# A change to a kernel

A Trainium2 kernel in raw Bass. Each change is traced through the code before it is run; then its result is given, and at the end why.

## The inputs

From the reference program:

~~~python
D_MODEL = 1024
BATCH = 1
SEQ = 256
DEPTH = 2
N_MIXERS = 4
GROUP_WIDTH = D_MODEL // N_MIXERS
HEADS = 4
HEAD_DIM = GROUP_WIDTH // HEADS
CONV_WIDTH = 3
SGU_CHUNK = 128
GLA_KEY_DIM = HEAD_DIM // 2
GLA_GATE_RANK = 16
GLA_GATE_NORMALIZER = 16.0
LA_CHUNK = 16
D_FF = 2816
N_EXPERTS = 8
TOP_K = 2
D_FF_EXPERT = 3584
N_MOD = 6
N_DENSE_LAYERS = (DEPTH + 1) // 2
N_MOE_LAYERS = DEPTH // 2
EPS = 1e-6
PROJ_SIZES = (
    GROUP_WIDTH, GROUP_WIDTH, GROUP_WIDTH,
    GROUP_WIDTH, GROUP_WIDTH,
    HEADS * GLA_KEY_DIM, HEADS * GLA_KEY_DIM, GROUP_WIDTH,
    GLA_GATE_RANK, GROUP_WIDTH,
    GROUP_WIDTH, GROUP_WIDTH, GROUP_WIDTH, GROUP_WIDTH,
)
IN_PROJ_WIDTH = sum(PROJ_SIZES)
N_EVEN = (DEPTH + 1) // 2
N_ODD = DEPTH // 2
RMS_EPS = 1e-6
GDN_HEADS = 4
GDN_DK = 128
GDN_DV = 128
GDN_QK_W = GDN_HEADS * GDN_DK
GDN_V_W = GDN_HEADS * GDN_DV
GDN_CONV = 4
GDN_CHUNK = 64
POOL_WINDOWS = (2, 4, 8, 16)
POOL_GROUPS = len(POOL_WINDOWS)
POOL_GROUP_W = 128
ATT_DH = 128
def setup_inputs(seed=0):
    out = dict(first_inputs(seed))
    for name, value in second_inputs(seed + 1).items():
        if name != "x":
            out[name + "_2"] = value
    return out
def setup_inputs(seed=0):
    import zlib
    import numpy as np
    out = dict(_drawn_inputs(seed))
    spreads = {}
    factors = {'norm_mix_g': 2.978,
     'norm_ffn_g': 3.814,
     'final_norm_g': 2.713,
     'sgu_norm_g': 8.0,
     'sgu_b': 8.0,
     'gla_b_gate': 6.918,
     'gla_norm_g': 8.0,
     'hgrn_lower_bounds': 5.284,
     'hgrn_norm_g': 8.0,
     'ada_b_2': 3.76,
     'norm_mix_2': 8.0,
     'norm_ffn_2': 6.972,
     'gdn_norm_2': 8.0,
     'pool_scale_2': 2.834,
     'att_q_norm_2': 8.0,
     'att_k_norm_2': 21.583,
     'ffn_conv_b_2': 26.535}
    for name, (base, spread) in spreads.items():
        noise = np.random.default_rng([zlib.crc32(name.encode()), seed]).standard_normal(out[name].shape)
        drawn = base * np.exp(spread * noise) if base else spread * noise
        out[name] = jnp.asarray(drawn.astype(out[name].dtype))
    for name, factor in factors.items():
        out[name] = (out[name] * factor).astype(out[name].dtype)
    return out
~~~

## The kernel

This version passes the check below. Parts that the changes do not touch are left out, as marked.

~~~python
from contextlib import ExitStack
import concourse.bass as bass
import numpy as np
from concourse import mybir
F32 = mybir.dt.float32
ALU = mybir.AluOpType
ACT = mybir.ActivationFunctionType
AX = mybir.AxisListType.X
P = 128
D = 1024
KD = D // P
T = 256
# ... lines 13 to 15 left out
COLS = 256
# ... lines 17 to 19 left out
MOD_LEAD = 2 * KD * P // COLS
MOD_GROUP = 3
# ... lines 22 to 43 left out
class Steps:
    def __init__(self, sem, names):
        self.sem, self.names, self.count = sem, names.split(), 0
    def step(self, name):
        assert self.names[self.count % len(self.names)] == name, (name, self.names[self.count % len(self.names)])
        self.count += 1
        return self.sem, 1
    def at(self, name, use):
        return self.sem, use * len(self.names) + self.names.index(name) + 1
# ... lines 53 to 58 left out
def stream_plan(plan):
# ... lines 60 to 64 left out
    for n, kind in enumerate(plan):
# ... lines 66 to 71 left out
        if n == 0:
            put("mod_rest", MOD_SLOTS - MOD_LEAD)
# ... lines 74 to 76 left out
    for n in range(len(plan)):
        put(f"mod{n}", MOD_SLOTS if n else MOD_LEAD)
# ... lines 79 to 117 left out
def build_program(nc, x_in, params_in, consts_in, stream_in, out, plan=PLAN):
# ... lines 119 to 123 left out
    with ExitStack() as ctx:
        def sb(name, shape):
            return ctx.enter_context(nc.sbuf_tensor(name, shape, F32))
        def sem(name):
            return ctx.enter_context(nc.semaphore(name))
        def steps(name, names):
            return Steps(sem(name), names)
# ... lines 131 to 207 left out
        column, partition = take(P), take(1)
        most = take(1)
        moe_n = taken[0]
        comb_b = take(EXPERTS * NT * P).rearrange("p (e t m) -> p e t m", e=EXPERTS, t=NT)
        spot_b = take(EXPERTS * NT * P).rearrange("p (e t m) -> p e t m", e=EXPERTS, t=NT)
        h_tok = yT[:, :, :].rearrange("p k t -> p (k t)").rearrange("p (t d) -> p t d", t=NT)
        gathered_h = pflat[:, 0:KD * P].rearrange("p (k m) -> p k m", k=KD)
        expert_out = pflat[:, 1024:2048]
        pick = pflat[:, 2048:2048 + NT * P].rearrange("p (t m) -> p t m", t=NT)
        put_back = pflat[:, 2304:2304 + T]
        taken[0] = 0
        qkv = take(12 * T).rearrange("p (n t) -> p n t", n=12)
        l2 = take(8 * T)
        ab = take(NT * 8).rearrange("p (t e) -> p t e", t=NT)
        abt = take(NT * 8).rearrange("p (t e) -> p t e", t=NT)
        beta, gdec, anex, gccol, egc, kdf, bege = take(8), take(8), take(4), take(8), take(8), take(8), take(8)
        spread = take(2 * 8 * P).rearrange("p (a n m) -> p a n m", a=2, n=8)
        dec = take(8 * P)
        decs = take(8 * P)
        egrow = take(4 * P)
        qg = take(4 * P)
        kb = take(8 * P).rearrange("p (t n) -> p t n", t=NT)
        LT = take(8 * P).rearrange("p (t n) -> p t n", t=NT)
        PT = take(8 * P).rearrange("p (t n) -> p t n", t=NT)
        vb = take(8 * P)
        kbe, kdec = take(4 * P), take(4 * P)
        poolb = [ff_hid[:, :, :], pflat[:, 5120:6144].rearrange("p (n t) -> p n t", n=4)]
        X = pflat[:, 0:1024].rearrange("p (t n) -> p t n", t=NT)
        XT = pflat[:, 1024:2048].rearrange("p (t n) -> p t n", t=NT)
        Y = pflat[:, 2048:3072].rearrange("p (t n) -> p t n", t=NT)
        poolx = pflat[:, 4096:5120].rearrange("p (n t) -> p n t", n=4)
        MT = ff_silu[:, :, :].rearrange("p a t -> p (a t)").rearrange("p (t n) -> p t n", t=NT)
        vnew = l2[:, 0:1024].rearrange("p (t n) -> p t n", t=NT)
        wTn, S1 = l2[:, 1024:1536], l2[:, 1536:2048]
        zsilu = ff_mid[:, :, :].rearrange("p a t -> p (a t)")
        gosq = spread[:, 0, :, :].rearrange("p n m -> p (n m)")
        gorn = spread[:, 1, :, :].rearrange("p n m -> p (n m)")
        used.append(taken[0])
        taken[0] = 0
        qraw = take(2 * 512).rearrange("p (a n) -> p a n", a=2)
        qsq = take(2 * 512).rearrange("p (a n) -> p a n", a=2)
        qrn = take(2 * 512).rearrange("p (a n) -> p a n", a=2)
        qk = pflat[:, 0:6144].rearrange("p (b a g h t) -> p b a g h t", b=2, a=2, g=3, h=2)
        vtok = take(2 * 3 * 512).rearrange("p (b g t d) -> p b g t d", b=2, g=3, t=2)
        logit = take(2 * 768).rearrange("p (a n) -> p a n", a=2)
        prob = take(2 * 768).rearrange("p (a n) -> p a n", a=2)
        probT = take(2 * 768).rearrange("p (a n m) -> p a n m", a=2, n=6)
        top_q, neg_q, sum_q, inv_q = take(16), take(16), take(16), take(16)
        qgain = take(1)
        mod_at = work_n - MOD_SLOTS * COLS - MOD_GROUP * SLOT
        mod_ring = work[:, mod_at:mod_at + MOD_GROUP * SLOT].rearrange("p (s k n) -> p s k n", s=MOD_GROUP, k=KD)
        mod_acc = work[:, work_n - MOD_SLOTS * COLS:work_n].rearrange("p (s n) -> p s n", s=MOD_SLOTS)
        lead_ring = work[:, 0:MOD_LEAD * SLOT].rearrange("p (s k n) -> p s k n", s=MOD_LEAD, k=KD)
        lead_acc = pflat[:, 0:MOD_LEAD * COLS].rearrange("p (s n) -> p s n", s=MOD_LEAD)
        assert mod_at >= moe_n, (mod_at, moe_n)
        weights_here = [sem(f"weights_here{i}") for i in range(RING)]
        weights_used = sem("weights_used")
        x_here, params_here, consts_here, stored = sem("x_here"), sem("params_here"), sem("consts_here"), sem("stored")
        cond_act = steps("cond_act", "cond")
        mod_here = sem("mod_here")
        mod_part = sem("mod_part")
        mod_lead_pe, mod_rest_pe = steps("mod_lead_pe", "s"), steps("mod_rest_pe", "s")
        mod_lead, mod_rest = steps("mod_lead", "m"), steps("mod_rest", "m")
        x_vec = steps("x_vec", "x")
        norm_act = steps("norm_act", "squares root")
        norm_pe = steps("norm_pe", "sum")
        norm_vec = steps("norm_vec", "gain rstd " + " ".join(f"s{k}" for k in range(KD)))
        shift_act = steps("shift_act", " ".join(f"h{k}" for k in range(KD)))
        proj_act = steps("proj_act", "p")
        ffn_half = sem("ffn_half")
        ffn_mid = sem("ffn_mid")
        ffn_silu = sem("ffn_silu")
        ffn_hid = sem("ffn_hid")
        ffn_conv = sem("ffn_conv")
        zero_pool = steps("zero_pool", "zero")
        lb_vec = steps("lb_vec", "max d sum inv lb om")
        lb_act = steps("lb_act", "exp")
        glow_pe = steps("glow_pe", "glow z")
        gla_act = steps("gla_act", "glow t1 ln exps gate")
        gla_vec = steps("gla_vec", "z abs min run dist ku")
        hgrn_act = steps("hgrn_act", "e lnf exps gate")
        hgrn_vec = steps("hgrn_vec", "add sig f key run dist ku")
        v_pool = steps("v_pool", "vg0 vg1 vh0 vh1")
        la_pe = steps("la_pe", " ".join(f"{n}{m}" for m in "gh" for n in ("tr", "sa", "sb", "u0", "u1", "o", "ms")))
        la_act = steps("la_act", " ".join(f"{n}{m}" for m in "gh" for n in ("ku", "osq", "root")))
        la_vec = steps("la_vec", " ".join(f"{n}{m}" for m in "gh" for n in (
            ["sa", "sb"] + [f"st{c}" for c in range(1, NCH)] + ["rn", "on", "y"])))
        sgu_pool = steps("sgu_pool", "w")
        sgu_act = steps("sgu_act", "sq root")
        sgu_vec = steps("sgu_vec", "sum mu d rs vn mix y")
        sgu_pe = steps("sgu_pe", "mix")
        conv_vec = steps("conv_vec", "cv c0 c1 c2 y")
        moe_pe = steps("moe_pe", "logits turned spots rows")
        moe_act = steps("moe_act", "turned exp rows")
        moe_vec = steps("moe_vec", "copy max neg " + " ".join(f"gt{t} eq{t} low{t} sum{t} rk{t}" for t in range(NT)) +
                        " sel pick den inv w spots spot most flag spread")
        again_here = [sem(f"again_here{i}") for i in range(RING)]
        passes = []
        for r, (here, used) in enumerate(((weights_here, weights_used), (again_here, sem("again_used")))):
            passes.append(dict(
                here=here, used=used,
                lower=steps(f"moe_lower{r}", "s"),
                picks=sem(f"moe_picks{r}"),
                backs=sem(f"moe_backs{r}"),
                gathered=sem(f"moe_gathered{r}"),
                tokens=sem(f"moe_tokens{r}"),
                silu=sem(f"moe_silu{r}"),
                hid=sem(f"moe_hid{r}"),
                turned=sem(f"moe_turned{r}"),
                hid_t=sem(f"moe_hid_t{r}"),
                outs=sem(f"moe_outs{r}"),
                scattered=sem(f"moe_scattered{r}"),
                added=sem(f"moe_added{r}")))
        gdn_pe = steps("gdn_pe", "ab gc grows l2 brows kk0 kk1 tr " +
                       " ".join(f"{s}{l}{t}" for l in range(LEVELS) for s in "yz" for t in range(NT)) +
                       " v0 w s1 v1 o ms pool")
        gdn_act = steps("gdn_act", "e ln dec silu_qk sq silu_v l2root vb " +
                        " ".join(f"y{l}{t}" for l in range(LEVELS) for t in range(NT)) +
                        " vn0 w S1 vn1 osq root zs pool")
        gdn_vec = steps("gdn_vec", "ab adt aabs b1 b2 sp g spread gcc dd dm a0 a1 a2 a3 b0 b4 b5 b6 l2i qkn kb0 kb1 qg "
# ... lines 328 to 351 left out
        def chunks_of(kind):
            return 0 if kind == "first1" else DENSE_CHUNKS
        tiles_before, total = [], 0
        for kind in plan:
            tiles_before.append(total)
            total += 2 * chunks_of(kind)
        mid_before, total = [], 0
        for kind in plan:
            mid_before.append(total)
            total += 2 * chunks_of(kind) if kind in ("even", "odd") else 0
        conv_before = [2 * DENSE_CHUNKS * sum(k in ("even", "odd") for k in plan[:n]) for n in range(len(plan))]
        proj_before = [sum({"first0": 12, "first1": 12, "even": 10, "odd": 0}[k] for k in plan[:n])
                       for n in range(len(plan))]
        def mod_columns(layer, what):
            a = layer * MODS + what * KD
            return mod[:, a:a + KD]
        def slots_before(m):
            return MOD_LEAD + (m - 1) * MOD_SLOTS if m else 0
        def cond_of(m):
            return cond[:, 0 if plan[m].startswith("first") else 1, :]
        norms = []
        for n, kind in enumerate(plan):
            norms += [(n, 0), (n, 1)] + ([(n, 2)] if kind == "first1" else [])
        def x_ready(u):
            if norms[u - 1][1] == 2:
                return norm_vec.at("s7", u - 1)
            return x_vec.at("x", u - 1 - sum(which == 2 for _, which in norms[:u]))
        def norm_gain(n, which):
            kind, layer = plan[n], LAYER[plan[n]]
            if which == 2:
                return param("final_norm_g")
            if kind.startswith("first"):
                return param(("norm_mix_g", "norm_ffn_g")[which], layer, 2)
            return param(("norm_mix_2", "norm_ffn_2")[which], {"even": 0, "odd": 1}[kind], 2)
        moe_first = place[f"ffn{plan.index('first1')}"] if "first1" in plan else 0
        EXPERT_SLOTS = 3 * EXPERT_CHUNKS
        EXPERT_ROUNDS = EXPERT_SLOTS // RING
        def each_expert(eng, visit):
            visit(0)
            with eng.Fori(1, EXPERTS - 1) as e:
                visit(e)
            visit(EXPERTS - 1)
        def expert_chunks(eng, step):
            step(0, 0, 0)
            step(0, 1, 1)
            with eng.Fori(1, EXPERT_CHUNKS // 2 - 1) as i:
                step(i, 0, None)
                step(i, 1, None)
            step(EXPERT_CHUNKS // 2 - 1, 0, EXPERT_CHUNKS - 2)
            step(EXPERT_CHUNKS // 2 - 1, 1, EXPERT_CHUNKS - 1)
        def is_first(e, c=0):
            return isinstance(e, int) and e == 0 and c in (0, 1)
        def is_last(e, c=EXPERT_CHUNKS - 1):
            return isinstance(e, int) and e == EXPERTS - 1 and c == EXPERT_CHUNKS - 1
        def more_tokens(eng):
            eng.wait_ge(*moe_vec.at("flag", 0))
            return eng.value_load(flag[0:1, 0:1], min_val=0, max_val=1) > 0
# ... lines 409 to 414 stand in the diff
                hi = max(lo, end // RING * RING)
                for n in list(range(first, lo)):
                    if n >= RING:
                        sp.wait_ge(weights_used, n - RING + 1)
                    sp.dma_start(ring[:, n % RING, :], stream_in[n]).then_inc(weights_here[n % RING], 16)
                if hi > lo:
                    with sp.Fori(lo // RING, hi // RING) as i:
                        for r in range(RING):
                            sp.wait_ge(weights_used, (i - 1) * RING + r + 1)
                            sp.dma_start(ring[:, r, :],
                                         stream_in[bass.ds(i * RING + r, 1)].rearrange("a p n -> p (a n)"))\
                              .then_inc(weights_here[r], 16)
                for n in range(hi, end):
                    sp.wait_ge(weights_used, n - RING + 1)
                    sp.dma_start(ring[:, n % RING, :], stream_in[n]).then_inc(weights_here[n % RING], 16)
            if "first1" in plan:
                moe_end = moe_first + 3 * MOE_CHUNKS
                load(0, moe_end)
                with sp.If(more_tokens(sp)):
                    sp.wait_ge(weights_used, moe_end)
                    for n in range(RING):
                        sp.dma_start(ring[:, (moe_first + n) % RING, :], stream_in[moe_first + n])\
                          .then_inc(again_here[(moe_first + n) % RING], 16)
                    with sp.Fori(1, 3 * MOE_CHUNKS // RING) as i:
                        for r in range(RING):
                            sp.wait_ge(passes[1]["used"], (i - 1) * RING + r + 1)
                            sp.dma_start(ring[:, (moe_first + r) % RING, :],
                                         stream_in[bass.ds(i * RING + (moe_first + r), 1)]
                                         .rearrange("a p n -> p (a n)"))\
                              .then_inc(again_here[(moe_first + r) % RING], 16)
                    sp.wait_ge(passes[1]["used"], 3 * MOE_CHUNKS)
                load(moe_end, total_slots)
            else:
                load(0, total_slots)
            sp.wait_ge(*x_ready(len(norms)))
            sp.dma_start(out, xT[:, :, :]).then_inc(stored, 16)
            sp.wait_ge(stored, 16)
        @block.gpsimd
        def _(pool):
            def first_mixers(l):
                n = firsts[l]
                if l == 0:
                    pool.wait_ge(consts_here, 16)
                    pool.wait_ge(params_here, 16)
                if n:
                    pool.wait_ge(*mod_rest.at("m", n))
                else:
                    pool.wait_ge(mod_part, MOD_LEAD * KD)
                for buf in (gq, gqe, hq, hqe):
                    last = pool.memset(buf, 0.0)
                last.then_inc(*zero_pool.step("zero"))
                pool.tensor_tensor(sgu_w, param("sgu_w", LAYER[plan[firsts[l]]], 2).rearrange("p (h t) -> p h t", h=HEADS),
                                   const("upto").unsqueeze(1).to_broadcast([P, HEADS, P]), ALU.mult)\
                    .then_inc(*sgu_pool.step("w"))
                for m, slot in (("g", AV), ("h", HI)):
                    if m == "g":
                        pool.wait_ge(*proj_act.at("p", proj_before[n] + 11))
                    for tt in range(NT):
                        if m == "g" and tt == 0:
                            pass
                        elif tt == 1:
                            pool.wait_ge(*la_pe.at("u0" + m, l))
                        else:
                            pool.wait_ge(*la_pe.at("u1g", l))
                        pool.tensor_tensor(
                            v_chunks.rearrange("p (c v) -> p c v", c=8),
                            proj[:, slot, tt, :].unsqueeze(1).to_broadcast([P, 8, T]),
                            const("chunk_of").unsqueeze(2).to_broadcast([P, 8, T]), ALU.mult)\
                            .then_inc(*v_pool.step(f"v{m}{tt}"))
            def even_mixers(n):
                pool.wait_ge(*proj_act.at("p", proj_before[n] + 9))
                src = poolx
                for j in range(4):
                    d, lag = poolb[j % 2], 2 ** j
                    if j:
                        pool.wait_ge(*gdn_pool.at(f"w{lag}", 0))
                    pool.tensor_copy(d[:, j:4, 0:lag], src[:, j:4, 0:lag])
                    pool.tensor_tensor(d[:, j:4, lag:T], src[:, j:4, lag:T], src[:, j:4, 0:T - lag], ALU.add)\
                        .then_inc(*gdn_pool.step(f"w{2 * lag}"))
                    src = d
                pool.wait_ge(*gdn_pool.at("w16", 0))
                counts = const("per_count").rearrange("p (g t) -> p g t", g=4)
                for g in range(4):
                    d = poolb[g % 2][:, g, :]
                    last = pool.tensor_tensor(d, d, counts[:, g, :], ALU.mult)
                last.then_inc(*gdn_pool.step("count"))
                pool.wait_ge(*gdn_pool.at("count", 0))
                for g in range(4):
                    d = poolb[g % 2][:, g, :]
                    last = pool.tensor_tensor(d, d, poolx[:, g, :], ALU.subtract)
                last.then_inc(*gdn_pool.step("less"))
                pool.wait_ge(*gdn_vec.at("b6", 0))
                for buf in (X, XT):
                    last = pool.tensor_copy(buf.rearrange("p t (h n) -> p (t h) n", h=HEADS),
                                            const("ident").unsqueeze(1).to_broadcast([P, 8, P]))
                last.then_inc(*gdn_pool.step("ident"))
            for n, kind in enumerate(plan):
                if kind.startswith("first"):
                    first_mixers(firsts.index(n))
                elif kind == "even":
                    even_mixers(n)
        @block.scalar
        def _(act):
            act.dma_start(params[:, :], params_in).then_inc(params_here, 16)
            for s in range(MOD_LEAD):
                act.dma_start(lead_ring[:, s, :, :].rearrange("p k n -> p (k n)"), stream_in[place["mod0"] + s])\
                   .then_inc(mod_here, 16)
            act.dma_start(xT[:, :, :], x_in).then_inc(x_here, 16)
            act.dma_start(consts[:, :], consts_in).then_inc(consts_here, 16)
            act.wait_ge(params_here, 16)
            act.activation(cond[:, 0, :], param("c"), ACT.Silu)
            act.activation(cond[:, 1, :], param("c_2"), ACT.Silu).then_inc(*cond_act.step("cond"))
            act.wait_ge(*lb_vec.at("d", 0))
            act.activation(lbw[:, 1:3, :], lbw[:, 1:3, :], ACT.Exp).then_inc(*lb_act.step("exp"))
            def norm(n, which):
                u = norms.index((n, which))
                if u == 0:
                    act.wait_ge(x_here, 16)
                else:
                    act.wait_ge(*x_ready(u))
                act.activation(yT[:, :, :], xT[:, :, :], ACT.Square).then_inc(*norm_act.step("squares"))
                act.wait_ge(*norm_pe.at("sum", u))
                act.activation(rstd[:, :], bank(4, 0, T), ACT.Sqrt, bias=EPS, scale=1.0 / D)\
                   .then_inc(*norm_act.step("root"))
                if which == 2:
                    return
                shift = mod_columns(n, 3 * which)
                for k in range(KD):
                    act.wait_ge(*norm_vec.at(f"s{k}", u))
                    act.activation(hT[:, k, :], yT[:, k, :], ACT.Identity, bias=shift[:, k:k + 1])\
                       .then_inc(*shift_act.step(f"h{k}"))
            def load_modulation(m, group):
                act.wait_ge(mod_part, group * (MOD_GROUP * KD) + slots_before(m) * KD)
                for s in range(MOD_GROUP):
                    act.dma_start(mod_ring[:, s, :, :].rearrange("p k n -> p (k n)"),
                                  stream_in[bass.ds(group * MOD_GROUP + (place[f"mod{m}"] + s), 1)]
                                  .rearrange("a p n -> p (a n)")).then_inc(mod_here, 16)
            def evacuate(n, slots):
                for s in slots:
                    act.wait_ge(weights_used, place[f"in{n}"] + s + 1)
                    act.activation(proj[:, s, :, :], bank(s % 4).rearrange("p (a t) -> p a t", a=2), ACT.Copy)\
                       .then_inc(*proj_act.step("p"))
            def exps(l, steps_act, steps_vec, decay, dist, run, e, scale):
                act.wait_ge(*steps_vec.at("dist", l))
                act.activation(e[:, 0, :], dist[:, 0, :], ACT.Exp, scale=scale)
                act.activation(e[:, 1, :], dist[:, 0, :], ACT.Exp, scale=-scale)
                act.activation(e[:, 2, :], dist[:, 1, :], ACT.Exp, scale=scale)
                act.activation(e[:, 3, :], run, ACT.Exp, scale=scale)
                act.activation(decay, run.rearrange("p (c i) -> p c i", i=LA)[:, :, LA - 1], ACT.Exp, scale=scale)\
                   .then_inc(*steps_act.step("exps"))
            def first_mixers(l):
                n = firsts[l]
                act.wait_ge(*glow_pe.at("glow", l))
                act.activation(glow[0:16, :], bank(4, 0, T)[0:16, :], ACT.Copy).then_inc(*gla_act.step("glow"))
                evacuate(n, [HF])
                act.wait_ge(*gla_vec.at("abs", l))
                act.activation(gt, gt, ACT.Exp, scale=-1.0).then_inc(*gla_act.step("t1"))
                act.wait_ge(*proj_act.at("p", proj_before[n] + HF))
                act.activation(hz, proj[:, HF, :, :].rearrange("p a t -> p (a t)"), ACT.Exp, scale=-1.0)\
                   .then_inc(*hgrn_act.step("e"))
                act.wait_ge(*gla_act.at("t1", l))
                act.activation(gt, gt, ACT.Ln, bias=1.0).then_inc(*gla_act.step("ln"))
                exps(l, gla_act, gla_vec, gdecay, gd, gb, ge, 1.0 / 16.0)
                evacuate(n, [HQ])
                act.wait_ge(*hgrn_vec.at("key", l))
                act.activation(hz, hf, ACT.Ln).then_inc(*hgrn_act.step("lnf"))
                evacuate(n, [HI, AQK])
# ... lines 582 to 806 left out
        def _(pe):
# ... lines 808 to 827 left out
            def modulate(count):
                for _ in range(min(count, MOD_SLOTS - MOD_LEAD - mod_done[0])):
# ... lines 830 to 852 left out
            def la(l, m, between):
# ... lines 854 to 880 left out
                for tt in range(NT):
# ... lines 882 to 884 left out
                    for b in range(4):
                        if m == "g":
                            last = mm(bank(b), ku_tok[:, tt * P:tt * P + P], v_chunks[:, b * 512:b * 512 + 512])
                        else:
                            f, half = b // 2, b % 2
                            v = v_chunks.rearrange("p (c v) -> p c v", c=8)[:, 4 * half:4 * half + 4, f * P:f * P + P]
# ... lines 891 to 896 left out
                for half in range(2):
                    for vt in range(2):
                        h = 2 * vt + half
                        for tt in range(NT):
                            a = vt * T + tt * P
                            mm(bank(5, a, a + P)[64 * half:64 * half + 64, :], proj[:, slot, tt, h * 64:h * 64 + 64],
                               scores[:, tt, h * P:h * P + P], vt == 0 and tt == 0, False)
                        for c in range(1, NCH):
                            a = vt * T + c * LA
                            rq = qe[:, h, c * LA:c * LA + LA] if m == "g" else qe[:, vt, half, c * LA:c * LA + LA]
                            last = mm(bank(5, a, a + LA)[64 * half:64 * half + 64, :], st[:, c, h * 64:h * 64 + 64],
# ... lines 908 to 912 left out
            def first_mixers(l):
# ... lines 914 to 925 left out
                for half in range(2):
                    for vt in range(2):
                        h = 2 * vt + half
                        for tt in range(NT):
                            a = vt * T + tt * P
                            last = mm(bank(6, a, a + P)[64 * half:64 * half + 64, :], vn[:, tt, h * 64:h * 64 + 64],
# ... lines 932 to 1130 left out
            def experts(r):
# ... lines 1132 to 1150 left out
                def up(half, s, e, i, u):
                    w = slot_here(s + half, e, i).rearrange("p (k n) -> p k n", k=4)
                    for k in range(4):
                        last = mm(bank(2 + u), gathered_h[:, 4 * half + k, :], w[:, k, :], half == 0 and k == 0,
                                  half == 1 and k == 3)
                    last.then_inc(m["used"], 1)
                def scatter(e, half):
                    if half == 0:
# ... lines 1159 to 1164 left out
                    for q in range(4):
                        d = 4 * half + q
# ... lines 1167 to 1238 left out
                up(0)
                for c in range(2):
                    up(c + 1)
                    down(c)
                with pe.Fori(0, (chunks - 1) // 2 - 1) as i:
                    for c in (2, 3):
                        up(c + 1, i)
                        down(c, i)
                for c in range(2 * ((chunks - 1) // 2), chunks - 1):
                    up(c + 1)
                    down(c)
                down(chunks - 1, final=True)
            pe.wait_ge(consts_here, 16)
            pe.wait_ge(params_here, 16)
            pe.wait_ge(mod_part, MOD_LEAD * KD)
            sum_modulation(5, lead_acc, 0, MOD_LEAD).then_inc(*mod_lead_pe.step("s"))
            for n, kind in enumerate(plan):
                if n:
                    pe.wait_ge(mod_part, slots_before(n + 1) * KD)
                    if plan[n - 1] == "first1":
                        pe.wait_ge(*x_ready(norms.index((n - 1, 2))))
                    sum_modulation(5, mod_acc, 0, MOD_LEAD).then_inc(*mod_lead_pe.step("s"))
                norm(n, 0)
                if n:
                    sum_modulation(7, mod_acc, MOD_LEAD, MOD_SLOTS).then_inc(*mod_rest_pe.step("s"))
                if kind.startswith("first"):
                    first_mixers(firsts.index(n))
                elif kind == "even":
                    even_mixers(n)
                else:
                    odd_mixers(n)
                out_product(n)
                norm(n, 1)
                if kind == "first1":
                    router(n)
                    experts(0)
                    with pe.If(more_tokens(pe)):
                        experts(1)
                    norm(n, 2)
                else:
                    feed_forward(n, kind)
        @block.vector
        def _(dve):
            def tt(o, a, b, op):
                return dve.tensor_tensor(o, a, b, op)
            def ts(o, a, s1, s2, op0, op1):
                return dve.tensor_scalar(o, a, s1, s2, op0, op1)
            def stt(o, a, s, b, op0, op1):
                return dve.scalar_tensor_tensor(o, a, s, b, op0, op1)
            def accumulate(m, slots, accs, ks, parts):
                for k in ks:
                    for s, (w, acc) in enumerate(zip(slots, accs)):
                        if k == 0:
                            last = ts(acc, w[:, 0, :], cond_of(m)[:, 0:1], None, ALU.mult, ALU.bypass)
                        else:
                            dve.wait_ge(mod_part, parts + ((k - 1) * len(slots) + s + 1))
                            last = stt(acc, w[:, k, :], cond_of(m)[:, k:k + 1], acc, ALU.mult, ALU.add)
                        last.then_inc(mod_part, 1)
            def mod_parts(m, group, ks):
                if ks[0] == 0:
                    dve.wait_ge(mod_here, group * (16 * MOD_GROUP) + 16 * (slots_before(m) + MOD_GROUP))
                accumulate(m, [mod_ring[:, s, :, :] for s in range(MOD_GROUP)],
                           [mod_acc[:, bass.ds(group * MOD_GROUP + s, 1), :].rearrange("p a n -> p (a n)")
                            for s in range(MOD_GROUP)],
                           ks, group * (MOD_GROUP * KD) + slots_before(m) * KD)
            def modulation_lead(m):
                a = m * MODS
                dve.wait_ge(*mod_lead_pe.at("s", m))
                tt(mod[:, a:a + 2 * KD], bank(5, 0, 2 * KD), param("b_mod")[:, a:a + 2 * KD], ALU.add)\
                    .then_inc(*mod_lead.step("m"))
            def modulation_rest(m):
                a, b = m * MODS + 2 * KD, (m + 1) * MODS
                if m:
                    dve.wait_ge(*mod_rest_pe.at("s", m - 1))
                else:
                    dve.wait_ge(weights_used, place["mod_rest"] + MOD_SLOTS - MOD_LEAD)
                tt(mod[:, a:b], bank(7, 0, b - a), param("b_mod")[:, a:b], ALU.add).then_inc(*mod_rest.step("m"))
            def norm(n, which):
                u = norms.index((n, which))
                if which < 2:
                    dve.wait_ge(*(mod_rest if which else mod_lead).at("m", n))
                    if u:
                        dve.wait_ge(*norm_vec.at("s7", u - 1))
                    last = stt(gain[:, :], mod_columns(n, 3 * which + 1), 1.0, norm_gain(n, which), ALU.add, ALU.mult)
                else:
                    dve.wait_ge(*norm_vec.at("s7", u - 1))
                    last = dve.tensor_copy(gain[:, :], norm_gain(n, which))
                last.then_inc(*norm_vec.step("gain"))
                dve.wait_ge(*norm_act.at("root", u))
                dve.reciprocal(rstd[:, :], rstd[:, :]).then_inc(*norm_vec.step("rstd"))
                dve.wait_ge(*norm_vec.at("rstd", u))
                for k in range(KD):
                    o = xT if which == 2 else yT
                    stt(o[:, k, :], xT[:, k, :], gain[:, k:k + 1], rstd[:, :], ALU.mult, ALU.mult)\
                        .then_inc(*norm_vec.step(f"s{k}"))
            def lower_bounds():
                raw = param("hgrn_lower_bounds").rearrange("p (l f) -> p l f", l=2)
                tt(lbw[:, 0, :], raw[:, 0, :], raw[:, 1, :], ALU.max).then_inc(*lb_vec.step("max"))
                dve.wait_ge(*lb_vec.at("max", 0))
                tt(lbw[:, 1, :], raw[:, 0, :], lbw[:, 0, :], ALU.subtract)
                tt(lbw[:, 2, :], raw[:, 1, :], lbw[:, 0, :], ALU.subtract).then_inc(*lb_vec.step("d"))
                dve.wait_ge(*lb_act.at("exp", 0))
                tt(lbw[:, 3, :], lbw[:, 1, :], lbw[:, 2, :], ALU.add).then_inc(*lb_vec.step("sum"))
                dve.wait_ge(*lb_vec.at("sum", 0))
                dve.reciprocal(lbw[:, 4, :], lbw[:, 3, :]).then_inc(*lb_vec.step("inv"))
                dve.wait_ge(*lb_vec.at("inv", 0))
                dve.memset(lbs[:, 0, 0, :], 0.0)
                dve.memset(lbs[:, 0, 1, :], 1.0)
                tt(lbs[:, 1, 0, :], lbw[:, 2, :], lbw[:, 4, :], ALU.mult).then_inc(*lb_vec.step("lb"))
                dve.wait_ge(*lb_vec.at("lb", 0))
                ts(lbs[:, 1, 1, :], lbs[:, 1, 0, :], -1.0, 1.0, ALU.mult, ALU.add).then_inc(*lb_vec.step("om"))
                dve.wait_ge(*lb_vec.at("om", 0))
            def running(vec, l, run, log, dist, w):
                dve.tensor_tensor_scan(run, const("restart")[:, 0:w], log, 0.0, ALU.mult, ALU.add)\
                   .then_inc(*vec.step("run"))
                dve.wait_ge(*vec.at("run", l))
                c = run.rearrange("p (c i) -> p c i", i=LA)
                d = [dist[:, a, :].rearrange("p (c i) -> p c i", i=LA) for a in range(2)]
                shape = [P, w // LA, LA]
                tt(d[0], c, c[:, :, LA // 2:LA // 2 + 1].to_broadcast(shape), ALU.subtract)
                tt(d[1], c[:, :, LA - 1:LA].to_broadcast(shape), c, ALU.subtract).then_inc(*vec.step("dist"))
# ... lines 1360 to 1521 left out
            def experts(r):
# ... lines 1523 to 1536 left out
                def add(e, half):
                    dve.wait_ge(m["scattered"], 2 * e + (1 + half))
                    for q in range(4):
                        d = 4 * half + q
# ... lines 1541 to 1573 left out
            def even_mixers(n):
# ... lines 1575 to 1592 left out
                stt(th(gdec), abt[:, :, 4:8], 0.0, abt[:, :, 0:4], ALU.max, ALU.add).then_inc(*v.step("sp"))
                after("sp")
# ... lines 1595 to 1713 left out
            def out_update(n):
                g = mod_columns(n, 2)
                dve.wait_ge(*mod_rest.at("m", n))
                for s in range(4):
                    dve.wait_ge(weights_used, place[f"out{n}"] + s + 1)
                    for t in range(2):
                        d = 2 * s + t
                        last = stt(xT[:, d, :], bank(s, t * T, t * T + T), g[:, d:d + 1], xT[:, d, :],
                                   ALU.mult, ALU.add)
                last.then_inc(*x_vec.step("x"))
            def feed_forward(n, kind):
                base, first, chunks = tiles_before[n], place[f"ffn{n}"], chunks_of(kind)
                convolved = kind in ("even", "odd")
                def visit(c, odd):
                    late = not isinstance(c, int) or c >= 2
                    def up_here(j):
                        if j == 0:
                            dve.wait_ge(ffn_half, base // 2 + c + 1)
                        else:
                            dve.wait_ge(weights_used, ff_slot(first, c) + 2)
                    if convolved:
                        layer = LAYER[kind]
                        wa = param_at["ffn_conv_w_2"][0] + layer * FF_TILES * 3
                        ba = param_at["ffn_conv_b_2"][0] + layer * FF_TILES
                        def col(a, per, extra=0):
                            return params[:, bass.ds(c * (2 * per) + (a + extra), 1)]
                        for back in range(3):
                            if back:
                                dve.wait_ge(ffn_conv, conv_before[n] + 2 * c + back)
                            for j in range(2):
                                b = 2 * odd + j
                                if back == 0:
                                    up_here(j)
                                    if late:
                                        dve.wait_ge(ffn_silu, base + 2 * c + j - 3)
                                    last = ts(ff_mid[:, b, :], bank(4 + b, 0, T), col(wa, 3, 3 * j + 2),
                                              col(ba, 1, j), ALU.mult, ALU.add)
                                else:
                                    last = stt(ff_mid[:, b, back:T], bank(4 + b, 0, T - back),
                                               col(wa, 3, 3 * j + 2 - back), ff_mid[:, b, back:T], ALU.mult, ALU.add)
                                if back == 2:
                                    last.then_inc(ffn_mid, 1)
                            if back < 2:
                                last.then_inc(ffn_conv, 1)
                    for j in range(2):
                        b = 2 * odd + j
                        dve.wait_ge(ffn_silu, base + 2 * c + j + 1)
                        if late:
                            dve.wait_ge(weights_used, first + 3 * c - 1)
                        tt(ff_hid[:, b, :], bank(4 + b, T, 2 * T), ff_silu[:, b, :], ALU.mult).then_inc(ffn_hid, 1)
                    if n + 1 < len(plan) and not isinstance(c, int):
                        mod_parts(n + 1, c - 2, range(KD))
                each_chunk(dve, chunks, visit)
                g = mod_columns(n, 5)
                dve.wait_ge(weights_used, first + 3 * chunks)
                for d in range(KD):
                    last = stt(xT[:, d, :], bank(d // 2, d % 2 * T, d % 2 * T + T), g[:, d:d + 1], xT[:, d, :],
# ... lines 1771 to 1787 stand in the diff
                    first_mixers(firsts.index(n))
                    if n == 0:
                        modulation_rest(0)
                elif kind == "even":
                    even_mixers(n)
                else:
                    odd_mixers(n)
                out_update(n)
                norm(n, 1)
                if kind == "first1":
                    router(n)
                    experts(0)
                    with dve.If(more_tokens(dve)):
                        experts(1)
                    dve.wait_ge(passes[0]["added"], 2 * EXPERTS)
                    dve.tensor_copy(den, top).then_inc(*x_vec.step("x"))
                    norm(n, 2)
                else:
                    feed_forward(n, kind)
def column_slots(w, first=0, last=None):
    w = w[:, first:last]
    return w.reshape(KD, P, w.shape[1] // COLS, COLS).transpose(2, 1, 0, 3).reshape(-1, P, SLOT)
def row_slots(w):
    return w.reshape(w.shape[0] // COLS, 2, P, D).transpose(0, 2, 1, 3).reshape(-1, P, SLOT)
def columns(v):
    return np.asarray(v).reshape(-1, P).T
def lay_stream(a, plan):
    place = stream_plan(plan)
    stream = np.empty((place["all"], P, SLOT), np.float32)
    def put(at, slots):
        stream[at:at + len(slots)] = slots
    mods = {"first0": ("w_ada", 0), "first1": ("w_ada", 1), "even": ("ada_w_2", 0), "odd": ("ada_w_2", 1)}
    at_mod = [np.asarray(a[mods[k][0]][mods[k][1]]) for k in plan]
    lead = column_slots(at_mod[0])
    put(place["mod0"], lead[:MOD_LEAD])
    put(place["mod_rest"], lead[MOD_LEAD:])
    for n, kind in enumerate(plan):
        if n:
            put(place[f"mod{n}"], column_slots(at_mod[n]))
        at = place[f"in{n}"]
        layer = 1 if kind in ("first1", "odd") else 0
        if kind.startswith("first"):
            w = a["w_in"][layer]
            for s in range(12):
                put(at + s, column_slots(w, COLUMN_OF[s], COLUMN_OF[s] + COLS))
            put(place[f"out{n}"], column_slots(a["w_out"][layer]))
        elif kind == "even":
            w = a["ev_w_in_2"][0]
            put(at, column_slots(w, 0, 2048))
            put(at + 8, column_slots(w, 2056, 2568))
            put(place[f"out{n}"], column_slots(a["ev_w_out_2"][0]))
        else:
            w = a["od_w_in_2"][0]
            for hp in range(ATT_HEADS // 2):
                for s in range(9):
                    c = s * D + hp * COLS
# ... lines 1844 to 1919 left out
~~~

## The check

Each version is built for the chip and then run in the instruction-level simulator with its race detector on. The run must end, and the outputs must be finite and agree with the reference within bounds. A version can fail by a data race, a semaphore race, a deadlock, NaN or inf, wrong values, a read of memory that it has not written, or a refusal by the build. The simulator fills memory that was never written with NaN and refuses most reads of bytes that still belong to an earlier tile.

## Change 1, to the kernel above

~~~diff
--- before.py
+++ after.py
@@ -409,6 +409,7 @@
         block = ctx.enter_context(nc.Block())
         @block.sync
         def _(sp):
+            sp.wait_ge(mod_here, 16 * (MOD_LEAD // 2))
             def load(first, end):
                 lo = min(end, -(-first // RING) * RING)
                 lo = max(lo, min(RING, end))
@@ -1771,17 +1772,18 @@
                                ALU.mult, ALU.add)
                 last.then_inc(*x_vec.step("x"))
             dve.wait_ge(params_here, 16)
-            dve.wait_ge(consts_here, 16)
             lower_bounds()
             dve.wait_ge(*cond_act.at("cond", 0))
-            for half in range(2):
-                group = range(half * MOD_LEAD // 2, (half + 1) * MOD_LEAD // 2)
+            for start in range(0, MOD_LEAD, 2):
+                group = range(start, start + 2)
                 dve.wait_ge(mod_here, 16 * (group[-1] + 1))
                 accumulate(0, [lead_ring[:, s, :, :] for s in group], [lead_acc[:, s, :] for s in group], range(KD),
                            group[0] * KD)
             for n, kind in enumerate(plan):
                 modulation_lead(n)
                 norm(n, 0)
+                if n == 0:
+                    dve.wait_ge(consts_here, 16)
                 if n:
                     modulation_rest(n)
                 if kind.startswith("first"):
~~~

### Trace

1. Hunks in order.
 - Hunk 1: SP gets a first instruction `sp.wait_ge(mod_here, 16 * (MOD_LEAD // 2))`. It touches semaphore `mod_here` only.
 - Hunk 2a: `dve.wait_ge(consts_here, 16)` leaves its place before `lower_bounds()`.
 - Hunk 2b: the lead accumulation goes from two groups of four slots to groups of two. It touches `lead_ring`, `lead_acc`, `mod_here`, `mod_part`.
 - Hunk 2c: the `consts_here` wait returns after `norm(0, 0)`, under `if n == 0`.

2. Constants. `MOD_LEAD = 2 * KD * P // COLS` = 2·8·128/256 = 8. The SP wait is therefore for 64.

3. Hunk 1: can SP block for ever? The scalar stream opens with `act.dma_start(params...)`, then eight `lead_ring` DMAs, each `.then_inc(mod_here, 16)`. No wait stands before them, so `mod_here` reaches 128 without help from SP. Those DMAs read `stream_in` directly, not `ring`. SP passes at 64 and goes on to `load`. Its later waits on `weights_used` keep their numbers. SP reads no byte of `lead_ring`, so which DMAs supplied the 64 makes no difference to its data. PE waits longer on `weights_here`, but the release depends only on the scalar queue. No cycle arises here.

4. Hunk 2b, group bounds. `range(0, 8, 2)` gives starts 0, 2, 4, 6 and groups {0,1}, {2,3}, {4,5}, {6,7}. Waits are 16·(group[-1]+1) = 32, 64, 96, 128. Every slot from 0 to 7 is visited once, and the last wait equals the eight DMAs' total, so it can be met.

5. Do the `mod_part` counts still agree? `parts` = group[0]·8 = 0, 16, 32, 48. Each group issues 8·2 = 16 increments, so each base equals the count of increments before that group.
 - First trip, start 0: k=0 writes acc 0 and acc 1, increments 1 and 2. At k=1, s=0 waits for 0+0+0+1 = 1, the write of acc 0. At s=1 it waits for 2, the write of acc 1.
 - Middle, start 4, k=3, s=1: the wait is 32 + (2·2+1+1) = 38. Within the group, the operation k=2, s=1 is number 6, so it is increment 38. Right.
 - Last, start 6, k=7, s=1: the wait is 48 + 12+2 = 62, the increment of k=6, s=1. The operation itself gives 64.
 The read-after-write distance is now two instructions instead of four, but each accumulation waits for its own producer's completion increment. The Trainium skill's VectorE page warns that the drain alone does not make a same-engine read safe; the explicit `dve.wait_ge(mod_part, ...)` supplies what it asks. `mod_part` is incremented only by DVE in the printed lines, on a strict FIFO engine.

6. Consumers of the total: PE, gpsimd `first_mixers` and `load_modulation(1, 0)` wait for 64 = `MOD_LEAD * KD` or `slots_before(1) * KD`. The total of 4·16 = 64 is kept. For m=1, `mod_here` is awaited at 48·group + 16·(8+3), also unchanged.

7. Could the wait at 32 be met by the wrong DMAs? Eight DMAs share `mod_here`, and the Trainium skill's DMA page says that an intermediate multiple of 16 can be reached by partial counts of a later DMA. On silicon that concern is real at 32, 64 and 96; it already existed at 64 before the change. All eight come from one scalar queue with the same shape, and the version accepted by the race detector contained an intermediate wait on exactly these increments. Intermediate thresholds gain two places, not a new kind of ordering. This remains the residual risk rather than a finding.

8. Hunks 2a and 2c: who on DVE reads `consts` before the new wait? `lower_bounds` reads `param("hgrn_lower_bounds")`, `lbw`, `lbs`. `accumulate` reads `cond` and `lead_ring`. `modulation_lead(0)` reads bank 5 and `b_mod`. `norm(0, 0)` reads `mod`, `norm_gain`, `rstd`, `xT`. None calls `const`. `params_here` is still awaited first. The first printed const read is `const("restart")` in `running`, reached from `first_mixers(0)`, after the moved wait.

9. Does `norm(0, 0)` need that wait indirectly? Its `rstd` comes through `norm_act` root, behind `norm_pe` sum; PE has its own `pe.wait_ge(consts_here, 16)`. `xT` is covered by scalar's `x_here` wait before `squares`. The consts DMA is issued before any scalar wait, so the DVE wait ends.

10. Operands keep their form: `[P, 256]` slices with a `[P, 1]` scalar, all SBUF. Weighing: counts close, the moved wait still precedes its readers, and SP depends on unconditional DMAs. The riskiest access is the DVE read of slots 0 and 1 after `mod_here` 32; `dve.wait_ge(mod_here, 16 * (group[-1] + 1))` covers it in the queue order that the check has accepted. A pass is forecast, with a semaphore finding at that wait the main alternative.

Verdict before the run: it passes the check (chance of passing: 91 in 100).

### Result

The version failed with a semaphore race.

~~~text
SemaphoreRace: DVE (I-7234) waits for semaphore $112 mod_here >= 32, which can be met by Activation (I-377) (incremented it to 16), Activation (I-378) (incremented it to 32) and also by Activation (I-383) (incremented it to 112), Activation (I-384) (incremented it to 128): on hardware the wait may pass after either.
~~~

## Trying a fix

DVE's first lead wait counts two increments, I-377 to 16 and I-378 to 32. I-383 and I-384, reaching 112 and 128, are slots 6 and 7 on the same semaphore, ordered after neither the wait nor both counted DMAs, since engines are not ordered. Step 7 raised this risk but dismissed it from the accepted wait at 64. That wait followed `dve.wait_ge(consts_here, 16)`, and `consts` is queued behind all eight slots; its full count likely placed every slot increment before the wait. Moving it in hunk 2 exposed the fault. SP's new wait for 64 has the same slip. Each pair needs its own semaphore, awaited in full at 32. Restoring the constants wait would undo the move and leave SP exposed. `mod_parts` must then drop `MOD_LEAD` from its count.

~~~diff
--- before.py
+++ after.py
@@ -266,4 +266,5 @@
         cond_act = steps("cond_act", "cond")
         mod_here = sem("mod_here")
+        lead_here = [sem(f"lead_here{i}") for i in range(MOD_LEAD // 2)]
         mod_part = sem("mod_part")
         mod_lead_pe, mod_rest_pe = steps("mod_lead_pe", "s"), steps("mod_rest_pe", "s")
@@ -410,5 +411,6 @@
         @block.sync
         def _(sp):
-            sp.wait_ge(mod_here, 16 * (MOD_LEAD // 2))
+            for pair in range(MOD_LEAD // 4):
+                sp.wait_ge(lead_here[pair], 32)
             def load(first, end):
                 lo = min(end, -(-first // RING) * RING)
@@ -520,5 +522,5 @@
             for s in range(MOD_LEAD):
                 act.dma_start(lead_ring[:, s, :, :].rearrange("p k n -> p (k n)"), stream_in[place["mod0"] + s])\
-                   .then_inc(mod_here, 16)
+                   .then_inc(lead_here[s // 2], 16)
             act.dma_start(xT[:, :, :], x_in).then_inc(x_here, 16)
             act.dma_start(consts[:, :], consts_in).then_inc(consts_here, 16)
@@ -1298,5 +1300,5 @@
             def mod_parts(m, group, ks):
                 if ks[0] == 0:
-                    dve.wait_ge(mod_here, group * (16 * MOD_GROUP) + 16 * (slots_before(m) + MOD_GROUP))
+                    dve.wait_ge(mod_here, group * (16 * MOD_GROUP) + 16 * (slots_before(m) - MOD_LEAD + MOD_GROUP))
                 accumulate(m, [mod_ring[:, s, :, :] for s in range(MOD_GROUP)],
                            [mod_acc[:, bass.ds(group * MOD_GROUP + s, 1), :].rearrange("p a n -> p (a n)")
@@ -1777,5 +1779,5 @@
             for start in range(0, MOD_LEAD, 2):
                 group = range(start, start + 2)
-                dve.wait_ge(mod_here, 16 * (group[-1] + 1))
+                dve.wait_ge(lead_here[start // 2], 32)
                 accumulate(0, [lead_ring[:, s, :, :] for s in group], [lead_acc[:, s, :] for s in group], range(KD),
                            group[0] * KD)
~~~

Each pair semaphore receives exactly two increments of 16, so a wait for 32 counts everything and no later slot can meet it. SP still waits for the first four slots. `mod_here` now starts with modulation 1: its first group gives 48, and the corrected wait is also 48. The risks are four more semaphores, a left-out user of `mod_here`, and an ordering that only the early constants wait supplied. The printed readers show none, so a pass is likely. Chance of passing: 86 in 100.

The patched version passed the check.

The pass bears out that the counts were the fault and that four pair semaphores with the smaller `mod_parts` count close it; the patched version was not run on a chip. It cures the fault and adds no order beyond the awaited pairs. The late constants wait and the groups of two stay. SP now needs slots 0 to 3 themselves, where the wait for 64 took any four slots' worth of increments. That hunk was not run alone, so the refusal of SP's old wait is unproven. That no left-out line uses `mod_here` was a guess.

## Why change 1 failed

A wait must not be one that different unordered increments can meet. An increment that it did not count is safe when ordered after the wait or after the counted ones. Before the change, the wait at 64 stood behind the full count of `consts_here`. The Trainium skill's DMA page says that a semaphore increment lands only after every earlier write from that SDMA engine. With the same engines in use, as for 128-partition tiles, that full count implies that all eight slots had landed. That this is why the check accepted 64 is likely, not shown.

A chip could be harmed: the same page reports stale reads when DMAs in flight share a semaphore, and `accumulate` reads `lead_ring` straight after the wait.

The trace in hindsight. Step 7 named the real hazard, then closed it with "the version accepted by the race detector contained an intermediate wait on exactly these increments". It did not ask what stood before that wait. Steps 8 and 9 looked at the moved `dve.wait_ge(consts_here, 16)` only for readers of `consts` and for whether it ends, not for the ordering it gave over earlier DMAs of the same queue. So "not a new kind of ordering" was most likely false. The waits left before the loop, `params_here`, those inside `lower_bounds` and `cond_act`, follow only from the params DMA, which is issued before the lead slots.

Step 7's "it already existed at 64 before the change" likely falls with it. Step 10's claim that the wait for 32 "covers it in the queue order that the check has accepted" is false: the check had accepted no such wait without the `consts_here` wait in front of it.

Step 3 let the SP wait for 64 pass because SP reads no `lead_ring` bytes. That rules out harm to data, but the checker's rule concerns the wait itself, which likely would be refused as well (not run). The counts in steps 4 to 6 hold.

To carry over. When a change moves a wait on a later DMA below waits on partial counts of a semaphore shared by earlier DMAs in flight, check whether the moved wait was what made those counts unambiguous. If so, and the moved wait is to stay where it is, one sound cure is to give each awaited group its own semaphore, awaited at its full total.
